# A change to a kernel

A Trainium2 kernel in raw Bass. Each change is traced through the code before it is run; then its result is given, and at the end why.

## The inputs

From the reference program:

~~~python
D_MODEL = 1024
BATCH = 1
SEQ = 256
DEPTH = 1
HEAD_DIM = 64
N_DIFF_HEADS = D_MODEL // 256
DIFF_WIDTH = N_DIFF_HEADS * 2 * HEAD_DIM
N_NAT_HEADS = D_MODEL // 128
NAT_WIDTH = N_NAT_HEADS * HEAD_DIM
MIX_WIDTH = DIFF_WIDTH + NAT_WIDTH
GRID_W = 64
NAT_KH_MAX = 8
NAT_KW = 16
Q_BLOCK = 128
N_EXPERTS = 32
TOP_K = 4
D_FF_EXPERT = D_MODEL
SWIGLU_LIMIT = 7.0
SWIGLU_ALPHA = 1.702
MOE_BLOCK = 128
RMS_EPS = 1e-6
DEPTH_2 = 2
RET_HEADS = 4
RET_DK = 128
RET_DV = 128
RET_CHUNK = 128
ROPE_BASE = 10000.0
NSA_HEADS = 8
NSA_KV_GROUPS = 2
NSA_HPG = NSA_HEADS // NSA_KV_GROUPS
NSA_HD = 64
CMP_BLOCK = 32
CMP_STRIDE = 16
SLC_BLOCK = 64
N_SELECT = 8
FORCED_LOCAL = 2
FORCE_BONUS = 1.0e4
WINDOW = 512
HGRN_HEADS = 8
HGRN_DK = D_MODEL // HGRN_HEADS
HGRN_DV = D_MODEL // HGRN_HEADS
HGRN_CHUNK = 64
D_FF = -(-8 * D_MODEL // (3 * 256)) * 256
EPS = 1e-6
EVEN_IN = sum(EVEN_SIZES)
EVEN_MIX = RET_HEADS * RET_DV + NSA_HEADS * NSA_HD
ODD_IN = sum(ODD_SIZES)
N_ODD = DEPTH_2 // 2
def setup_inputs(seed=0):
    out = dict(first_inputs(seed))
    for name, value in second_inputs(seed + 1).items():
        if name != "x":
            out[name + "_2"] = value
    return out
def setup_inputs(seed=0):
    import zlib
    import numpy as np
    out = dict(_drawn_inputs(seed))
    spreads = {}
    factors = {'g_pre_mix': 3.09,
     'lam_k1': 3.615,
     'lam_q2': 3.624,
     'nat_rpb': 4.28,
     'g_post_ffn': 51.435,
     'b_router': 2.79,
     'b1': 8.0,
     'b2': 8.0,
     'cmp_pos_k_2': 200.0,
     'cmp_pos_v_2': 17.677,
     'hgrn_norm_g_2': 12.876,
     'cmp_w2_k_2': 8.395,
     'norm_mix_g_2': 3.394,
     'norm_ffn_g_2': 5.52,
     'cmp_w1_k_2': 2.951}
    for name, (base, spread) in spreads.items():
        noise = np.random.default_rng([zlib.crc32(name.encode()), seed]).standard_normal(out[name].shape)
        drawn = base * np.exp(spread * noise) if base else spread * noise
        out[name] = __import__('jax').numpy.asarray(drawn.astype(out[name].dtype))
    for name, factor in factors.items():
        out[name] = (out[name] * factor).astype(out[name].dtype)
    return out
~~~

## The kernel

This version passes the check below. Parts that the changes do not touch are left out, as marked.

~~~python
from collections import namedtuple
from contextlib import ExitStack
import numpy as np
import concourse.bass as bass
from concourse import mybir
F32 = mybir.dt.float32
I32 = mybir.dt.int32
U32 = mybir.dt.uint32
ALU = mybir.AluOpType
ACT = mybir.ActivationFunctionType
AX = mybir.AxisListType
P = 128
D = 1024
T = 256
KT = D // P
# ... lines 16 to 31 left out
LIMIT = 7.0
ALPHA = 1.702
# ... lines 34 to 45 left out
PER_EXPERT = 12
# ... lines 47 to 98 left out
N_EARLY = _columns(EARLY, [("ident", P), ("ones", P), ("eps", 2), ("before", P), ("slot", 2 * SLOTS), ("fold", E_N), ("pass_from", ALL_JOBS),
# ... lines 100 to 120 left out
ALL_COLUMNS, TWO_PARTS = (slice(0, 512),), (slice(0, 256), slice(256, 512))
EACH_PRODUCT, LAST_PRODUCTS = ([(name, part) for name in names for part in (TWO_PARTS if name == "P3" else ALL_COLUMNS)]
# ... lines 123 to 146 left out
def shape_constants():
# ... lines 148 to 152 left out
    put(early, EARLY, "ident", np.eye(P))
    put(early, EARLY, "ones", np.ones((P, P)))
# ... lines 155 to 200 left out
masks_built picks_built gathered half_saved xg_ready st_saved hidden hidden_read glu_ready sig_ready act_ready act_turned act_saved
y_saved pass_over b1_even b1_odd squares_added jobs_turned
moe_step job_chunk
# ... lines 204 to 208 left out
class Chain:
    def __init__(self, eng, sem):
        self.eng, self.sem, self.n, self.turn = eng, sem, 0, None
    def value(self):
        return self.n if self.turn is None else self.turn + self.n
    def link(self, ins):
        ins.then_inc(self.sem, 1)
        self.n += 1
        self.eng.wait_ge(self.sem, self.value())
def two_layer_program(nc, x, c, w_ada, b_ada, g_pre_mix, g_post_mix, w_in, w_out, lam_q1, lam_k1, lam_q2,
# ... lines 219 to 222 left out
    with ExitStack() as ctx:
        def sbuf(name, cols, dt=F32, rows=P):
            return ctx.enter_context(nc.sbuf_tensor(name, [rows, cols], dt))
        S = namedtuple("Semaphores", NAMES)(*[ctx.enter_context(nc.semaphore(n)) for n in NAMES])
# ... lines 227 to 230 left out
        sq = sbuf("sq", KT * T)
        mixT = sbuf("mixT", KT * T)
        small = sbuf("small", 1024)
        early_sb = sbuf("early_sb", N_EARLY)
        arena = sbuf("arena", 15900)
# ... lines 236 to 241 stand in the diff
            assert taken[0] <= 1024
            return small[:, taken[0] - cols:taken[0]]
        def const(name):
            return early_sb[:, EARLY[name][0]:EARLY[name][1]]
        ident, ones, before, slot_id, fold, window = (
            const(n) for n in ("ident", "ones", "before", "slot", "fold", "window"))
# ... lines 248 to 287 left out
        xg = region(2048, 2 * KT * SLOTS).rearrange("p (k s) -> p k s", s=2 * SLOTS)
        xg_stage = region(7424, KT * SLOTS).rearrange("p (k s) -> p k s", s=2 * SLOTS)
        act_T = region(3072, 512)
        y_sb = region(3584, 512)
        st_sb = [region(4096 + T * i, T) for i in range(2)]
# ... lines 293 to 300 stand in the diff
        routed = region(9096, TT * E_N).rearrange("p (a e) -> p a e", a=TT)
        logits = region(9160, TT * 36).rearrange("p (a e) -> p a e", a=TT)
        replaced = region(9232, TT * 36).rearrange("p (a e) -> p a e", a=TT)
        top8 = region(9304, TT * 8).rearrange("p (a e) -> p a e", a=TT)
        neg_top, gsum = region(9320, 2), region(9322, 2)
# ... lines 306 to 400 left out
        def _(sp):
# ... lines 402 to 439 left out
            def expert_chunks(e, wait):
                for j in range(PER_EXPERT):
# ... lines 442 to 450 left out
            with sp.Fori(0, E_N - 1) as e:
                last_job = sp.value_load(jobs[0:1, bass.ds(e + (2 * LISTED + 2), 1)], min_val=0, max_val=PER_EXPERT * 48)
                expert_chunks(e + 1, lambda j: sp.wait_ge(S.job_chunk, last_job + (j + 1)))
            sp.wait_ge(S.count_ready, 1)
            last_job = sp.value_load(jobs[0:1, 2 * LISTED + 1:2 * LISTED + 2], min_val=0, max_val=PER_EXPERT * 48)
            column_chunks(C_EIN, even_w_in_2[0], 14, 3352, order=EIN_ORDER,
                          also_free=lambda j: sp.wait_ge(S.job_chunk, last_job + (j + 1)))
# ... lines 458 to 521 left out
        def _(pe):
# ... lines 523 to 526 left out
            def keep_busy(n, home, width=512):
                for _ in range(n):
                    nc.tensor.matmul(home, ident, early_sb[:, 0:width], start=True, stop=True)
            def turn_c():
                pe.wait_ge(S.ident_loaded, 16)
                pe.wait_ge(S.c_loaded, 16)
                nc.tensor.transpose(bank[6][:, 0:KT], rows_c, ident[0:KT, 0:KT]).then_inc(S.c_turned, 1)
            def vector_columns():
                pe.wait_ge(S.vec_loaded, 16 * N_VEC)
                nc.tensor.transpose(bank[5][:, 0:120], rows_a[0:120, :], ident[0:120, 0:120])
                nc.tensor.transpose(bank[5][:, P:P + 2], rows_b[0:2, :], ident[0:2, 0:2])
                for i in range(2):
                    mm = nc.tensor.transpose(bank[5][:, 256 + 32 * i:288 + 32 * i], pos_rows[i], ident[0:32, 0:32])
                mm.then_inc(S.vec_turned, 1)
            def turn_x():
                pe.wait_ge(S.x_loaded, 16)
                for k in range(KT):
                    for a in range(TT):
                        mm = nc.tensor.transpose(bank[k // 2][:, (k % 2) * T + a * P:(k % 2) * T + (a + 1) * P],
                                                 x_tok[:, a, k * P:(k + 1) * P], ident)
                    if k % 2:
                        mm.then_inc(S.x_turned, 1)
            def lam_to_all():
                pe.wait_ge(S.lam_dots, 2)
                nc.tensor.matmul(bank[4][:, 0:2], ones[0:1, :], lam2[0:1, 0:2], start=True, stop=True) \
# ... lines 552 to 563 left out
            def ada_block(n):
# ... lines 565 to 570 left out
                for k in range(KT):
                    g = k % 4
                    mm = nc.tensor.matmul(home[32 * g:32 * g + 32, 256 * (n % 2):256 * (n % 2) + 256], silu_c[:, k, :], w[:, k, :],
                                          start=(n % 2 == 0 and k < 4), stop=(k >= 4), skip_group_check=True)
# ... lines 575 to 582 left out
            def ada_columns(n):
                pe.wait_ge(S.ada_saved, ADA_PAIRS + n + 1)
                for h in range(4):
                    mm = nc.tensor.matmul(ADA_HOME[n][:, 4 * h:4 * h + 4], ada_rows[n + 1][:, h * P:(h + 1) * P],
                                          ident[:, 0:P:32], start=True, stop=True)
# ... lines 588 to 595 left out
            def sum_squares(i, q):
                squares_here(i, q)
                for k in (2 * q, 2 * q + 1):
                    mm = nc.tensor.matmul(bank[6][:, 0:T], ones, sq[:, k * T:(k + 1) * T],
# ... lines 600 to 637 left out
            def turn_attention(u):
# ... lines 639 to 641 left out
                for m in range(1 if u < DIFF_HEADS else 2):
                    for b in range(TT):
                        for a in range(TT):
                            mm = nc.tensor.transpose(
                                bank[4 + m][:, b * T + a * P:b * T + (a + 1) * P],
                                score_sb[u % 2][:, m * 512 + a * T + b * P:m * 512 + a * T + (b + 1) * P], ident)
# ... lines 648 to 664 left out
            def ones_over(src, n, into, ready):
                for j in range(n):
                    mm = nc.tensor.matmul(bank[into + j][:, :], ones, src[:, 512 * j:512 * j + 512],
# ... lines 668 to 694 left out
            def win_part(i, pairs):
                if pairs[0] == 0:
                    arrived(C_WIN + i)
                w = cols(C_WIN + i)
                for k in (k for j in pairs for k in (2 * j, 2 * j + 1)):
                    pe.wait_ge(S.h_ready, k + 1)
                    for half in range(2):
                        mm = nc.tensor.matmul(bank[i][:, half * T:(half + 1) * T], w[:, k, half * P:(half + 1) * P],
                                              hT[:, k * T:(k + 1) * T], start=(k + half == 0), stop=(k == KT - 1),
                                              skip_group_check=True)
                if pairs[-1] == ADA_PAIRS - 1:
# ... lines 706 to 740 left out
            def out_first():
# ... lines 742 to 744 left out
                for n, some in enumerate((range(KT - 1), (KT - 1,))):
                    pe.wait_ge(S.mix_saved, UNITS - 1 + n)
                    for h in range(2):
                        for k in some:
                            mm = nc.tensor.matmul(bank[0][:, h * T:(h + 1) * T], w[:, k, h * P:(h + 1) * P],
                                                  mixT[:, k * T:(k + 1) * T], start=(h == 0 and k == 0), stop=(k == KT - 1),
                                                  skip_group_check=True)
# ... lines 752 to 766 left out
            def turn_mix(j):
                for k in (2 * j, 2 * j + 1):
                    for a in range(TT):
                        mm = nc.tensor.transpose(bank[(4, 2)[k // 4] + a][:, (k % 4) * P:(k % 4 + 1) * P],
                                                 hT[:, k * T + a * P:k * T + (a + 1) * P], ident)
# ... lines 772 to 775 left out
            for j in range(1, N_WOUT):
# ... lines 777 to 779 left out
                if j == 1:
                    for k in range(KT):
                        nc.tensor.matmul(bank[7][0:1, 0:E_N], mod[:, 24 + k:25 + k], router_w[:, k, :],
                                         start=(k == 0), stop=(k == KT - 1), skip_group_check=True)
                    for k in range(KT):
                        g = k % 4
                        nc.tensor.matmul(bank[7][E_N * g:E_N * (g + 1), T:2 * T], router_in[:, k, :], xT[:, k * T:(k + 1) * T],
                                         start=(k < 4), stop=(k >= 4), skip_group_check=True)
                    for a in range(TT):
                        mm = nc.tensor.matmul(bank[7][:, 128 + a:129 + a], rstd[0:1, a * P:(a + 1) * P], ones[0:1, 0:1],
                                              start=True, stop=True, skip_group_check=True)
                    mm.then_inc(S.shift_turned, 1)
                if j == 2:
                    pe.wait_ge(S.shift_row_ready, 1)
                    nc.tensor.matmul(bank[7][:, 0:E_N], ones[0:1, :], shift_row, start=True, stop=True)
# ... lines 795 to 800 left out
            for a in range(TT):
                mm = nc.tensor.transpose(bank[0][:, a * P:(a + 1) * P], sums_sb[:, a * P:(a + 1) * P], ident)
# ... lines 803 to 807 left out
            nc.tensor.matmul(bank[1][:, 0:2 * E_N], before, routed, start=True, stop=False, skip_group_check=True)
            nc.tensor.matmul(bank[1][:, E_N:3 * E_N], ones, routed[:, 0:1, :].broadcast_to([P, 2, E_N]), start=False, stop=False,
                             skip_group_check=True)
            nc.tensor.matmul(bank[1][:, 2 * E_N:3 * E_N], ones, routed[:, 1, :], start=False, stop=True,
                             skip_group_check=True).then_inc(S.ranks_ready, 1)
            keep_busy(1, bank[7])
            def gather(blocks, home):
                for k in blocks:
                    for a in range(TT):
                        mm = nc.tensor.matmul(home[:, (k % 4) * P:(k % 4 + 1) * P], h_tok[:, a, k * P:(k + 1) * P], pick[:, a, :],
                                              start=(a == 0), stop=(a == TT - 1))
                return mm
            def turn_gates(r, value, home):
                pe.wait_ge(S.masks_built, value)
                for a in range(TT):
                    mm = nc.tensor.transpose(home[:, a * P:(a + 1) * P], pick_g[r][:, a, :], ident)
                return mm
            def scatter(r, before, last=False):
                pe.wait_ge(S.y_saved, before)
                pe.wait_ge(S.st_saved, before + 1)
                for t in range(4):
                    for h in range(2):
                        k, half = 4 * h + t, slice(64 * h, 64 * h + 64)
                        mm = nc.tensor.matmul(bank[k // 2][:, (k % 2) * T:(k % 2 + 1) * T],
                                              y_sb[half, t * P:(t + 1) * P], st_sb[r][half, :], start=False, stop=last,
                                              skip_group_check=True)
                return mm
            def chunk_here(weights, j):
                pe.wait_ge(landed[(C_MOE + j) % RING], weights * 16 + 16 * ((C_MOE + j) // RING + 1))
            def first_matrix(weights, r, blocks):
                for k in blocks:
                    chunk_here(weights, k)
                    for q in range(2):
# ... lines 841 to 862 stand in the diff
                    for k in range(2):
                        f = 2 * (j - 8) + k
                        at = (f % 4) * P + (f // 4) * 64
                        for h in range(2):
                            mm = nc.tensor.matmul(bank[7][64 * h:64 * h + 64, :], act_T[:, at:at + 64],
                                                  w[:, k, 512 * h:512 * h + 512], start=(f == 0), stop=(f == 7))
                    mm.then_inc(S.job_chunk, 1)
            def expert(pair, r):
# ... lines 871 to 889 stand in the diff
                        mm = nc.tensor.matmul(home(k), h_tok[:, a, k * P:(k + 1) * P], pick[:, a, SLOTS * n:SLOTS * (n + 1)],
                                              start=(a == 0), stop=(a == TT - 1))
                return mm
            def second_biases():
                pe.wait_ge(S.gates_saved, 1)
                pe.wait_ge(S.count_ready, 1)
                for i in range(2):
                    for g in range(4):
                        rows = slice(E_N * g, E_N * (g + 1))
                        nc.tensor.matmul(bank[g][:, i * T:(i + 1) * T], b2_sb[rows, i * P:(i + 1) * P], gates_T[rows, :],
                                         start=(i == 0), stop=False, skip_group_check=True)
            def first_job():
# ... lines 902 to 908 left out
                first_matrix(0, 0, range(2))
                pe.wait_ge(S.ends_listed, 2)
                for i in range(3):
                    mm = nc.tensor.matmul(bank[1][0:1, P * (i + 1):P * (i + 2)], job_cols[:, i:i + 1], ident, start=True, stop=True)
# ... lines 913 to 915 left out
                    gather_one(0, (2 * n, 2 * n + 1), in_pairs).then_inc(S.first_gathered, 1)
                pe.wait_ge(S.first_saved, 2)
                first_matrix(0, 0, (2, 3))
                pe.wait_ge(S.gates_ready, 1)
# ... lines 920 to 929 stand in the diff
                for a in range(TT):
# ... lines 931 to 944 stand in the diff
            first_job()
            expert(0, 1)
            pe.wait_ge(S.count_ready, 1)
            turns = pe.value_load(jobs[0:1, 2 * LISTED:2 * LISTED + 1], min_val=E_N // 2, max_val=E_N // 2 + 8)
# ... lines 949 to 951 left out
            scatter(1, turns * 2, last=True).then_inc(S.pass_over, 1)
# ... lines 953 to 955 left out
            def turn_to_rows(q):
                pe.wait_ge(S.x_ready, 8 + q + 1)
                for k in (2 * q, 2 * q + 1):
                    for a in range(TT):
                        mm = nc.tensor.transpose(bank[2 + 2 * (k // 4) + a][:, (k % 4) * P:(k % 4 + 1) * P],
                                                 xT[:, k * T + a * P:k * T + (a + 1) * P], ident)
                if q % 2:
                    mm.then_inc(S.tok_turned, 1)
            def turn_gained(layer, j):
# ... lines 965 to 968 left out
                for k in (2 * j, 2 * j + 1):
                    for a in range(TT):
                        mm = nc.tensor.transpose(bank[GAIN_HOME[j % 2] + k % 2][:, a * P:(a + 1) * P],
                                                 x_rows[:, a, k * P:(k + 1) * P], ident)
# ... lines 973 to 1007 left out
            def nsa_score(u):
# ... lines 1009 to 1016 left out
                for h in range(2):
                    half, home = slice(64 * h, 64 * h + 64), bank[2 + h]
# ... lines 1019 to 1022 left out
            def nsa_turn(u):
# ... lines 1024 to 1035 left out
                for h in range(2):
                    for n in range(3):
                        mm = nc.tensor.transpose(bank[4 + h][:, n * P:(n + 1) * P], nsa_s[u % 2][:, h, n * P:(n + 1) * P],
                                                 ident)
# ... lines 1040 to 1072 left out
            def compress_scores():
# ... lines 1074 to 1076 left out
                for h in range(NSA_HEADS):
                    half = slice(64 * (h % 2), 64 * (h % 2) + 64)
# ... lines 1079 to 1083 left out
            def compress_turn(n):
                pe.wait_ge(S.cmp_probs, 1)
                pe.wait_ge(S.turned_saved, UNITS + (CMP_TURN_AT[n] - NSA_FIRST) // NSA_STEP)
                for i in (2 * n, 2 * n + 1):
                    for h in range(2):
                        for a in range(TT):
                            at = (TT * h + a) * P
                            mm = nc.tensor.transpose(bank[4 + i % 2][0:N_CMP, at:at + P], cmp_p[:, 8 * h + TT * i + a, :], ident)
# ... lines 1092 to 1118 left out
            def retention_ssq(p):
# ... lines 1120 to 1122 left out
                nc.tensor.matmul(bank[RET_SSQ_BANK[p]][:, :], ones, ret_sq, start=True, stop=True).then_inc(S.ret_ssq, 1)
# ... lines 1124 to 1150 left out
            def even_out_first():
# ... lines 1152 to 1154 left out
                for n, some in enumerate(((4, 5, 6, 7, 0, 1), (2, 3))):
# ... lines 1156 to 1158 left out
                    for a in range(TT):
                        for k in some:
                            mm = nc.tensor.matmul(bank[0][:, a * T:(a + 1) * T], mixT[:, k * T + a * P:k * T + (a + 1) * P],
                                                  w[:, k, :], start=(a == 0 and k == 4), stop=(k == 3), skip_group_check=True)
# ... lines 1163 to 1167 left out
            def ffn(first, layer):
                n = first
                x_blocks = hT[:, :].rearrange("p (k t) -> p k t", t=T)
                def turn_hidden(i):
# ... lines 1172 to 1174 left out
                    for a in range(TT):
                        for k in range(2):
                            mm = nc.tensor.transpose(bank[7][:, k * T + a * P:k * T + (a + 1) * P],
                                                     ffn_tok[a][:, k * P:(k + 1) * P], ident)
                    mm.then_inc(S.turned, 1)
                def products(i):
# ... lines 1181 to 1184 left out
                    def product(home, x, w, first, ready=None, blocks=range(4)):
                        for k in blocks:
                            if ready:
                                ready(k)
                            mm = nc.tensor.matmul(home, x[:, k, :], w[:, k, :], start=(first and k == 0), stop=(k == 3),
                                                  skip_group_check=True)
# ... lines 1191 to 1206 left out
                    def p3():
# ... lines 1208 to 1211 left out
                        for k in range(4):
                            mm = nc.tensor.matmul(homes[2], ffn_x[3][:, k, :], wb[:, 4 + k, :], start=False, stop=(k == 3),
                                                  skip_group_check=True)
# ... lines 1215 to 1270 left out
                def down_sums():
# ... lines 1272 to 1279 left out
                    for name, part in LAST_PRODUCTS:
                        if layer == 0 and part.start == 256:
                            turn_mixed(1)
                        for c in range(FFN_STEPS - DOWN_LAST, FFN_STEPS):
                            mm = down_product(c, name, part)
                            if part.start == 256 and c < FFN_STEPS - 1:
# ... lines 1286 to 1291 left out
            def turn_mixed(a):
                for half, saved in enumerate((S.y_out_saved, S.y_out_also)):
                    pe.wait_ge(saved, 2 - a)
                    for k in range(4):
                        mm = nc.tensor.transpose(bank[TURN_HOME[a][half]][:, k * P:(k + 1) * P],
                                                 y_block(a, half)[:, k * P:(k + 1) * P], ident)
# ... lines 1298 to 1369 left out
            def pair_product(g, name):
# ... lines 1371 to 1375 left out
                def product(home, x, w, first):
                    for k in range(4):
                        mm = nc.tensor.matmul(home, x[:, k, :], w[:, k, :], start=(first and k == 0), stop=(k == 3),
                                              skip_group_check=True)
# ... lines 1380 to 1410 left out
                for k in range(4):
                    mm = nc.tensor.matmul(homes[2], pair_x[3][:, k, :], wb[:, 4 + k, :], start=False, stop=(k == 3),
                                          skip_group_check=True)
                    if k in (0, 3):
                        mm.then_inc(S.chunk_done, 1)
            def turn_heads(g, a):
                pe.wait_ge(S.hg_mixed, 2 * g + 2 - a)
                for h in range(4):
                    mm = nc.tensor.transpose(bank[MIX_HOME[g][a]][:, h * P:(h + 1) * P],
                                             hg_o[:, a, (4 * g + h) * P:(4 * g + h + 1) * P], ident)
# ... lines 1421 to 1438 left out
            def odd_out_first():
# ... lines 1440 to 1442 left out
                for g, a in ((0, 1), (0, 0), (1, 1), (1, 0)):
                    pe.wait_ge(S.mix_ready, 4 + 2 * g + 1 - a)
                    for k in range(4 * g, 4 * g + 4):
                        if g == 0 and k == 3:
                            turn_heads(1, a)
                        mm = nc.tensor.matmul(bank[0][:, a * T:(a + 1) * T], mixT[:, k * T + a * P:k * T + (a + 1) * P],
                                              w[:, k, :], start=(g == 0 and a == 1 and k == 0), stop=(k == KT - 1),
                                              skip_group_check=True)
# ... lines 1451 to 1461 left out
        def _(act):
            def square(src, q):
                part = slice(512 * q, 512 * q + 512)
                return nc.scalar.activation(sq[:, part], src[:, part], ACT.Square).then_inc(S.sq_ready, 1)
# ... lines 1466 to 1469 left out
            def root(i):
                act.wait_ge(S.ssq_ready, i + 1)
                nc.scalar.activation(rstd[:, :], bank[6][:, 0:T], ACT.Sqrt, bias=eps6, scale=1.0 / D) \
                  .then_inc(S.root_ready, 1)
            def save(j, first, n, *jobs):
                act.wait_ge(S.chunk_done, first + n + 1)
                for dst, a, b, func, scale in jobs:
# ... lines 1477 to 1479 left out
                    ins = nc.scalar.activation(dst, src, func, scale=scale)
# ... lines 1481 to 1530 left out
            for slot in range(WIN_SLOTS + WIN_TAIL):
# ... lines 1532 to 1543 left out
                if slot == SUB_AT:
                    act.wait_ge(S.sub_ssq, 1)
                    nc.scalar.activation(sq[:, 1024:2048], psum[:, 1024:2048], ACT.Sqrt, bias=eps6, scale=1.0 / P) \
                      .then_inc(S.sub_root, 1)
            act.wait_ge(S.mod_ready, 1)
            for j in range(N_WOUT):
                act.wait_ge(S.chunk_done, C_WOUT + j + 1)
                for k in (2 * j, 2 * j + 1):
                    ins = nc.scalar.activation(hT[:, k * T:(k + 1) * T], bank[j % 2][:, (k % 2) * T:(k % 2 + 1) * T], ACT.Copy,
                                               scale=post_scale[:, k:k + 1])
                ins.then_inc(S.mp_ready, 1)
                nc.scalar.activation(sq[:, 512 * j:512 * j + 512], bank[j % 2], ACT.Square).then_inc(S.proj_saved, 1)
            def load_b1(r, row):
                act.dma_start(b1_rows[r][0:P:64], row.rearrange("a (h q n) -> (a q) h n", h=2, q=2)) \
# ... lines 1558 to 1566 left out
            for a in range(TT):
                ins = nc.scalar.activation(tok_rms[:, a:a + 1], tok_v[:, a:a + 1], ACT.Sqrt, bias=tok_x[:, a:a + 1],
                                           scale=tok_r1[:, a:a + 1])
# ... lines 1570 to 1574 left out
            def save_half(r, home, dst):
                for k in range(4):
                    ins = nc.scalar.activation(dst[:, k, :], home[:, k * P:(k + 1) * P], ACT.Identity,
                                               bias=mod[:, 24 + 4 * r + k:25 + 4 * r + k],
                                               scale=pre_scale[:, 8 + 4 * r + k:9 + 4 * r + k])
# ... lines 1580 to 1591 stand in the diff
            def save_one(n, k, home):
                return nc.scalar.activation(xg[:, k, SLOTS * n:SLOTS * (n + 1)], home, ACT.Identity,
                                            bias=mod[:, 24 + k:25 + k], scale=pre_scale[:, 8 + k:9 + k])
            def first_job():
                for n in range(4):
                    act.wait_ge(S.first_gathered, n + 1)
# ... lines 1598 to 1614 stand in the diff
            def expert(pair, r):
# ... lines 1616 to 1626 stand in the diff
                save_y(e)
            first_job()
            act.wait_ge(S.count_ready, 1)
            turns = act.value_load(jobs[0:1, 2 * LISTED:2 * LISTED + 1], min_val=E_N // 2, max_val=E_N // 2 + 8)
            expert(0, 1)
# ... lines 1632 to 1635 left out
            for q in range(4):
                square(psum, q)
            root(1)
            for q in range(4):
                act.wait_ge(S.x_ready, 8 + q + 1)
                for k in (2 * q, 2 * q + 1):
                    nc.scalar.activation(gained_4[:, k * T:(k + 1) * T], xT[:, k * T:(k + 1) * T], ACT.Copy,
                                         scale=cols_a[:, 88 + k:89 + k]).then_inc(S.g_ready, 1)
# ... lines 1644 to 1647 left out
            def save_even(i):
# ... lines 1649 to 1686 left out
                else:
                    save(j, C_EIN, i, (nsa_gate, 0, 48, ACT.Sigmoid, 1.0))
# ... lines 1689 to 1696 left out
            def nsa_save(u):
# ... lines 1698 to 1700 left out
                nc.scalar.activation(nsa_T[u % 2], psum[:, 4 * 512:6 * 512].rearrange("p (h n) -> p h n", h=2)[:, :, 0:384],
# ... lines 1702 to 1718 left out
            def compress_turned(n):
                act.wait_ge(S.cmp_turned, n + 1)
                nc.scalar.activation(cmp_T[:, 4 * n:4 * n + 4, :], tiles(psum[0:N_CMP, 2048:3072]), ACT.Copy) \
# ... lines 1722 to 1732 left out
            def retention_root(p):
                act.wait_ge(S.ret_ssq, p + 1)
                nc.scalar.activation(ret_r[p], bank[RET_SSQ_BANK[p]], ACT.Sqrt, bias=eps5, scale=1.0 / P).then_inc(S.ret_root, 1)
# ... lines 1736 to 1766 left out
            def gain_block(layer, j):
                k = 2 * j + 1
                act.wait_ge(S.x_turned, 4 + 4 * layer + j + 1)
                nc.scalar.activation(hT[:, k * T:(k + 1) * T], bank[GAIN_HOME[j % 2] + 1][:, 0:T], ACT.Copy,
                                     scale=cols_a[:, 104 + 8 * layer + k:105 + 8 * layer + k]).then_inc(S.h_ready, 1)
            def row_squares(layer, pair):
                act.wait_ge(S.proj_saved, 30 + (LAST_IN - 30) * layer + 2 * pair + 2)
                for a in range(TT):
                    if pair:
                        act.wait_ge(S.sq_ready, out_squares_at(layer, a + 1))
                    nc.scalar.activation(junk[a], x_block(a, pair), ACT.Square, scale=D ** -0.5,
# ... lines 1778 to 1785 left out
            def ffn(layer):
# ... lines 1787 to 1789 left out
                for i in range(FFN_STEPS):
# ... lines 1791 to 1805 left out
                    nc.scalar.activation(ffn_g[0], grown, ACT.Silu, scale=ffn_r[:, 0:1]).then_inc(S.ffn_silu, 1)
                    act.wait_ge(S.ffn_sum, sum_at(s, "c21"))
                    nc.scalar.activation(ffn_g[1], ffn_c21, ACT.Silu, scale=ffn_r[:, 1:2]).then_inc(S.ffn_silu, 1)
                save_hidden(FFN_STEPS - 1)
            def down_norm(layer):
# ... lines 1811 to 1813 left out
                def square_sum(n, src):
# ... lines 1815 to 1818 left out
                    nc.scalar.activation(junk[(0, 1, 0, 1, 1)[n]][:, at:at + src.shape[1]], src, ACT.Square, scale=D ** -0.5,
# ... lines 1820 to 1824 left out
                def scaled(n, a, src, dst):
                    nc.scalar.activation(dst, src, ACT.Copy, scale=y_rstd[:, n:n + 1]).then_inc(S.y_out_saved, 1)
# ... lines 1827 to 1843 left out
            def gain_mixed(a):
                act.wait_ge(S.tok_turned, 4 + 2 * (1 - a) + 1)
                for k in range(4):
                    ins = nc.scalar.activation(hT[:, k * T + a * P:k * T + (a + 1) * P], bank[TURN_HOME[a][0]][:, k * P:(k + 1) * P],
                                               ACT.Copy, scale=cols_a[:, 96 + k:97 + k])
# ... lines 1849 to 1851 left out
            def keep_v(j, part):
                save(34 + j, C_OIN, j, (hg_v[:, :, 256 * part:256 * part + 256], 0, 512, ACT.Copy, 1.0))
            keep_v(0, 0)
            for p in range(4):
                pair = slice(2 * p, 2 * p + 2)
                save(35 + 2 * p, C_OIN, 2 * p + 1, (hg_f[:, pair, :], 0, 512, ACT.Sigmoid, 1.0),
                     (hg_k[:, pair, :], 0, 512, ACT.Sigmoid, -1.0))
# ... lines 1859 to 1868 left out
            def gate_heads(g):
                for a in (1, 0):
# ... lines 1871 to 1874 left out
                    nc.scalar.activation(block, block, ACT.Sigmoid).then_inc(S.hg_gated, 1)
            def save_mix(g, a):
                act.wait_ge(S.tok_turned, 8 + 2 * g + 2 - a)
                dst = mixT[:, 4 * T * g:4 * T * (g + 1)].rearrange("p (h t) -> p h t", t=T)[:, :, a * P:(a + 1) * P]
                nc.scalar.activation(dst, bank[MIX_HOME[g][a]].rearrange("p (h t) -> p h t", t=P), ACT.Copy,
                                     scale=cols_b[:, 1:2]).then_inc(S.mix_ready, 1)
            keep_p1(0)
            keep_first(0)
            for p in range(4):
                act.wait_ge(S.hg_out, p + 1)
                nc.scalar.activation(hg_o[:, :, T * p:T * (p + 1)], bank[6 + p % 2].rearrange("p (a n) -> p a n", a=TT), ACT.Copy,
                                     scale=P ** -0.5).then_inc(S.hg_saved, 1)
                act.wait_ge(S.hg_saved, p + 1)
                for a in range(TT):
                    for h in (2 * p, 2 * p + 1):
                        nc.scalar.activation(hg_junk[TT * h + a], hg_o[:, a, h * P:(h + 1) * P], ACT.Square, scale=P ** -0.5,
# ... lines 1891 to 1909 left out
        def _(dve):
# ... lines 1911 to 1923 left out
            V.tensor_reduce(group_sum, ident[:, 0:P:32], AX.X, ALU.add).then_inc(S.c_cleared, 1)
# ... lines 1925 to 1927 left out
            for half in range(2):
                part = slice(64 * half, 64 * half + 64)
                ins = V.tensor_copy(pos_cols[part, :, :],
                                    bank[5][part, 256:320].rearrange("p (i j two) -> p i j two", i=2, two=2)[:, :, :, half])
# ... lines 1932 to 1944 left out
            for i in range(ADA_PAIRS):
                part, (a, b) = slice(512 * i, 512 * i + 512), (2 * i, 2 * i + 2)
                link(V.tensor_tensor(tiles(sq[:, part]), tiles(xT[:, part]), bcast(rstd[:, :], 2), ALU.mult))
# ... lines 1948 to 1998 left out
            def sub_scale(p):
                part = slice(512 * p, 512 * p + 512)
# ... lines 2001 to 2003 left out
                ins = V.scalar_tensor_tensor(out=mixT[:, part], in0=r, scalar=cols_b[:, 0:1], in1=mixT[:, part],
# ... lines 2005 to 2035 left out
            def x_times_mix(j):
                part = slice(512 * j, 512 * j + 512)
                dve.wait_ge(S.mp_ready, j + 1)
                V.tensor_tensor(x_by_m[j % 2], xT[:, part], hT[:, part], ALU.mult).then_inc(S.xm_ready, 1)
# ... lines 2040 to 2081 left out
            def tokens_of(half):
                dve.wait_ge(S.tok_turned, half + 1)
                part = slice(512 * half, 512 * half + 512)
                for a in range(TT):
                    ins = V.scalar_tensor_tensor(out=h_tok[:, a, part], in0=bank[(4, 2)[half] + a], scalar=tok_r1[:, a:a + 1],
                                                 in1=h_tok[:, a, part], op0=ALU.mult, op1=ALU.add)
# ... lines 2088 to 2099 left out
            pick_one(0, slice(0, 1)).then_inc(S.picks_built, 1)
# ... lines 2101 to 2103 left out
            link(V.tensor_tensor_scan(rank_of, ones[:, 0:ALL_JOBS], wanted, 0.0, ALU.mult, ALU.add))
            V.tensor_scalar(jobs[:, 2 * LISTED + 2:2 * LISTED + 2 + E_N],
                            rank_of[0:1, :].rearrange("p (e q) -> p e q", q=PASSES)[:, :, PASSES - 1],
                            float(PER_EXPERT), -float(PER_EXPERT), ALU.mult, ALU.add).then_inc(S.ends_listed, 1)
            tokens_of(1)
            for a in range(TT):
                ins = V.tensor_scalar(diag[:, a * P:(a + 1) * P], ident, tok_r1[:, a:a + 1], None, ALU.mult)
# ... lines 2111 to 2139 left out
                    ins = V.tensor_scalar(pick_g[r][:, a, :], slot_id, pos[:, a, bass.ds(place, 1)],
                                          gate[:, a, bass.ds(column, 1)], ALU.is_equal, ALU.mult)
                ins.then_inc(S.masks_built, 1)
            def place_at(n):
                return dve.value_load(jobs[0:1, bass.ds(n, 1)], min_val=0, max_val=PASSES * E_N)
# ... lines 2145 to 2159 stand in the diff
            V.tensor_copy(jobs[:, 0:2 * LISTED].rearrange("p (i n) -> p i n", i=2),
                          bank[1][0:1, P:3 * P].rearrange("p (i n) -> p i n", i=2)[:, :, 0:LISTED])
            V.tensor_scalar(jobs[:, 2 * LISTED + 1:2 * LISTED + 2], job_cols[0:1, 3:4], 2.0 * PER_EXPERT, -float(PER_EXPERT),
                            ALU.mult, ALU.add)
            V.tensor_copy(jobs[:, 2 * LISTED:2 * LISTED + 1], job_cols[0:1, 3:4]).then_inc(S.count_ready, 1)
# ... lines 2165 to 2171 left out
            dve.wait_ge(S.gathered, 1)
            pick_pair(lambda n: place_at(n + 2))
            dve.wait_ge(S.rstd_saved, 1)
            for q in range(4):
                part = slice(512 * q, 512 * q + 512)
                link(V.tensor_tensor(tiles(hT[:, part]), tiles(hT[:, part]), bcast(rstd[:, :], 2), ALU.mult))
                V.tensor_tensor(xT[:, part], xT[:, part], hT[:, part], ALU.add).then_inc(S.x_ready, 1)
            dve.wait_ge(S.st_turned, 1)
            pick_gates(0, place_at(2), column_at(2))
# ... lines 2181 to 2187 stand in the diff
                        dve.wait_ge(S.gathered, e + 1)
                        pick_pair(lambda n: place_at(i * 2 + (n + 2)))
                    pick_gates(1 - r, place_at(i * 2 + (r + 1)), column_at(i * 2 + (r + 1)))
                    activation(e, moe_chain)
            for q in range(4):
                dve.wait_ge(S.sq_ready, 4 * 1 + q + 1)
                for k in (2 * q, 2 * q + 1):
                    ins = V.tensor_scalar(mixT[:, k * T:(k + 1) * T], psum[:, k * T:(k + 1) * T],
# ... lines 2196 to 2198 left out
            for q in range(4):
                part = slice(512 * q, 512 * q + 512)
                link(V.tensor_tensor(tiles(mixT[:, part]), tiles(mixT[:, part]), bcast(rstd[:, :], 2), ALU.mult))
                V.tensor_tensor(xT[:, part], xT[:, part], mixT[:, part], ALU.add).then_inc(S.x_ready, 1)
# ... lines 2203 to 2210 left out
            def nsa_shift(u):
# ... lines 2212 to 2215 left out
                link(V.scalar_tensor_tensor(
                    out=s, in0=psum[:, 1024:2048].rearrange("p (h n) -> p h n", h=2)[:, :, 0:384],
# ... lines 2218 to 2246 left out
            def compress_weigh():
                dve.wait_ge(S.cmp_exp, 1)
                pairs = cmp_p.rearrange("p n c -> p (n c)").rearrange("p (i m) -> p i m", i=8)
                link(V.tensor_tensor(pairs, pairs, bcast(late_const("cmp_keep"), 8), ALU.mult))
# ... lines 2251 to 2272 left out
            def retention_weigh(p):
                dve.wait_ge(S.ret_scores, p + 1)
                V.tensor_tensor(weighted[p], psum[:, 1024:2048].rearrange("p (h n) -> p h n", n=512)[:, :, 0:384],
                                late_const("decay").rearrange("p (h n) -> p h n", h=RET_HEADS)[:, 2 * p:2 * p + 2, :],
                                ALU.mult).then_inc(S.ret_weighted, 1)
            def retention_scale(p):
                dve.wait_ge(S.ret_root, p + 1)
                link(V.reciprocal(ret_r[p], ret_r[p]))
                part = mixT[:, 512 * p:512 * p + 512]
                link(V.tensor_tensor(part, part, ret_r[p], ALU.mult))
            def retention_gate(p):
                dve.wait_ge(S.proj_saved, 16 + EIN_G[p] + 1)
                part = tiles(mixT[:, 512 * p:512 * p + 512])
                V.tensor_tensor(part, part, ret_g[:, 2 * p:2 * p + 2, :], ALU.mult).then_inc(S.mix_ready, 1)
# ... lines 2287 to 2310 left out
            def add_projection(first, layer, j0, col):
# ... lines 2312 to 2317 left out
                for j in range(4):
                    dve.wait_ge(S.chunk_done, first + j + 1)
                    part = x_rows[:, :, 256 * j:256 * j + 256]
                    V.tensor_tensor(part, part, tiles(bank[(j0 + j) % 2]), ALU.add).then_inc(S.proj_saved, 1)
# ... lines 2322 to 2668 left out
~~~

## The check

Each version is built for the chip and then run in the instruction-level simulator with its race detector on. The run must end, and the outputs must be finite and agree with the reference within bounds. A version can fail by a data race, a semaphore race, a deadlock, NaN or inf, wrong values, a read of memory that it has not written, or a refusal by the build. The simulator fills memory that was never written with NaN and refuses most reads of bytes that still belong to an earlier tile.

## Change 1, to the kernel above

~~~diff
--- before.py
+++ after.py
@@ -236,6 +236,7 @@
         jobs = sbuf("jobs", 2 * LISTED + 2 + E_N, I32, rows=1)
         psum = ctx.enter_context(nc.psum_tensor("psum", [P, 8 * 512], F32))
         bank = [psum[:, 512 * i:512 * i + 512] for i in range(8)]
+        GATE_HOME, ACT_HOME = bank[4][:, T:2 * T], (bank[4][:, 0:T], bank[5][:, T:2 * T])
         taken = [0]
         def carve(cols):
             taken[0] += cols
@@ -293,8 +294,6 @@
         pick = region(4608, TT * 2 * SLOTS).rearrange("p (a s) -> p a s", a=TT)
         pick_g = [region(4864 + 256 * i, TT * 2 * SLOTS).rearrange("p (a s) -> p a s", a=TT) for i in range(2)]
         glu, lin, sig, act_rows = (region(5376 + 512 * i, 512) for i in range(4))
-        hidden_pairs = [t.rearrange("p (q m k) -> p q m k", q=2, k=2) for t in (lin, sig)]
-        act_pairs = act_rows.rearrange("p (q k m) -> p q m k", q=2, k=2)
         b1_rows = [v[:, 0:1024].rearrange("p (h n) -> p h n", h=2) for v in (mixT, sq)]
         pos = region(15140, TT * (PASSES * E_N + 2)).rearrange("p (a e) -> p a e", a=TT)
         gate = region(9028, TT * 34).rearrange("p (a e) -> p a e", a=TT)
@@ -841,22 +840,24 @@
                         for h in range(2):
                             mm = nc.tensor.matmul(bank[4 + q][64 * h:64 * h + 64, :], xg[:, k, SLOTS * r:SLOTS * (r + 1)],
                                                   ring[(C_MOE + k) % RING][:, (2 * h + q) * 512:(2 * h + q + 1) * 512],
-                                                  start=(k == 0), stop=False)
+                                                  start=(k == 0), stop=(k == KT - 1), skip_group_check=True)
+                        if k == KT - 1 and q == 0:
+                            mm.then_inc(S.hidden, 1)
                     mm.then_inc(S.job_chunk, 1)
             def first_bias(pair, r):
                 pe.wait_ge((S.b1_even, S.b1_odd)[r], pair * 16 + 16)
                 for q in range(2):
                     for h in range(2):
-                        mm = nc.tensor.matmul(bank[4 + q][64 * h:64 * h + 64, :], ones[64 * q:64 * q + 1, 0:64],
-                                              b1_rows[r][64 * q:64 * q + 1, h, :], start=False, stop=True)
-                mm.then_inc(S.hidden, 1)
-            def turn_act(e):
-                pe.wait_ge(S.act_ready, e + 1)
-                for t in range(4):
-                    mm = nc.tensor.transpose(bank[4][:, t * P:(t + 1) * P], act_rows[:, t * P:(t + 1) * P], ident)
+                        nc.tensor.matmul(bank[4 + q][64 * h:64 * h + 64, :], ones[64 * q:64 * q + 1, 0:64],
+                                         b1_rows[r][64 * q:64 * q + 1, h, :], start=False, stop=False, skip_group_check=True)
+            def turn_act(e, q):
+                pe.wait_ge(S.act_ready, e * 2 + (q + 1))
+                for t in range(2):
+                    mm = nc.tensor.transpose(ACT_HOME[q][:, t * P:(t + 1) * P], act_rows[:, (2 * q + t) * P:(2 * q + t + 1) * P],
+                                             ident)
                 mm.then_inc(S.act_turned, 1)
-            def second_matrix(weights, e, chunks=range(8, 12)):
-                pe.wait_ge(S.act_saved, e + 1)
+            def second_matrix(weights, e, chunks):
+                pe.wait_ge(S.act_saved, e * 2 + (1 if chunks[-1] == 8 else 2))
                 for j in chunks:
                     chunk_here(weights, j)
                     w = ring[(C_MOE + j) % RING][:, :].rearrange("p (k n) -> p k n", k=2)
@@ -871,19 +872,22 @@
                 e = pair * 2 + r
                 weights = pe.value_load(jobs[0:1, bass.ds(pair * 2 + (LISTED + r), 1)], min_val=0, max_val=E_N - 1)
                 pe.wait_ge(S.xg_ready, pair + 1)
-                pe.wait_ge(S.hidden_read, e)
+                pe.wait_ge(S.hidden_read, e * 2)
                 pe.wait_ge(S.st_saved, e + 1)
-                first_matrix(weights, r, range(KT))
+                first_matrix(weights, r, range(3))
+                scatter(1 - r, e)
                 first_bias(pair, r)
-                scatter(1 - r, e)
+                first_matrix(weights, r, range(3, KT))
                 if r == 0:
                     pe.wait_ge(S.picks_built, pair + 3)
                 pe.wait_ge(S.half_saved, e)
-                gather(range(4 * r, 4 * r + 3), bank[6])
-                turn_act(e)
-                gather((4 * r + 3,), bank[6])
-                turn_gates(1 - r, e + 2, bank[5][:, 0:T]).then_inc(S.gathered, 1)
-                second_matrix(weights, e)
+                gather(range(4 * r, 4 * r + 2), bank[6])
+                turn_act(e, 0)
+                gather(range(4 * r + 2, 4 * r + 4), bank[6])
+                second_matrix(weights, e, (8,))
+                turn_act(e, 1)
+                turn_gates(1 - r, e + 2, GATE_HOME).then_inc(S.gathered, 1)
+                second_matrix(weights, e, (9, 10, 11))
             def gather_one(n, blocks, home):
                 for k in blocks:
                     for a in range(TT):
@@ -920,10 +924,10 @@
                 for a in range(TT):
                     mm = nc.tensor.transpose(bank[2][:, a * P:(a + 1) * P], gate_rows[:, a].rearrange("p g e -> p (g e)"), ident)
                 mm.then_inc(S.gates_turned, 1)
+                first_bias(0, 0)
                 for n in range(2, 4):
                     pe.wait_ge(S.first_saved, n + 1)
                     first_matrix(0, 0, (2 * n, 2 * n + 1))
-                first_bias(0, 0)
                 pe.wait_ge(S.picks_built, 2)
                 gather_one(1, range(KT), lambda k: bank[6][:, SLOTS * k:SLOTS * (k + 1)]).then_inc(S.gathered, 1)
                 pe.wait_ge(S.diag_ready, 1)
@@ -931,14 +935,15 @@
                     mm = nc.tensor.matmul(bank[7][:, a * P:(a + 1) * P], ones, diag[:, a * P:(a + 1) * P],
                                           start=True, stop=True)
                 mm.then_inc(S.rstd_spread, 1)
-                turn_act(0)
-                pe.wait_ge(S.hidden_read, 1)
+                for q in range(2):
+                    turn_act(0, q)
+                pe.wait_ge(S.act_saved, 1)
                 for r in range(2):
-                    mm = turn_gates(r, r + 1, bank[5][:, r * T:(r + 1) * T])
+                    mm = turn_gates(r, r + 1, bank[4][:, r * T:(r + 1) * T])
                 mm.then_inc(S.st_turned, 1)
                 second_biases()
                 pe.wait_ge(S.rstd_saved, 1)
-                second_matrix(0, 0)
+                second_matrix(0, 0, range(8, 12))
                 pe.wait_ge(S.picks_built, 3)
                 pe.wait_ge(S.xg_ready, 1)
                 gather(range(4), bank[6]).then_inc(S.gathered, 1)
@@ -1580,12 +1585,13 @@
                 ins.then_inc(S.half_saved, 1)
             def save_gates(r, home):
                 nc.scalar.activation(st_sb[r], home[:, 0:T], ACT.Copy).then_inc(S.st_saved, 1)
-            def gate_hidden(e):
-                act.wait_ge(S.glu_ready, e + 1)
-                nc.scalar.activation(sig, glu, ACT.Sigmoid, scale=ALPHA).then_inc(S.sig_ready, 1)
-            def save_act(e):
-                act.wait_ge(S.act_turned, e + 1)
-                nc.scalar.activation(act_T, bank[4], ACT.Copy).then_inc(S.act_saved, 1)
+            def gate_hidden(e, q):
+                part = slice(T * q, T * q + T)
+                act.wait_ge(S.glu_ready, e * 2 + (q + 1))
+                nc.scalar.activation(sig[:, part], glu[:, part], ACT.Sigmoid, scale=ALPHA).then_inc(S.sig_ready, 1)
+            def save_act(e, q):
+                act.wait_ge(S.act_turned, e * 2 + (q + 1))
+                nc.scalar.activation(act_T[:, T * q:T * q + T], ACT_HOME[q], ACT.Copy).then_inc(S.act_saved, 1)
             def save_y(e):
                 act.wait_ge(S.job_chunk, e * PER_EXPERT + PER_EXPERT)
                 nc.scalar.activation(y_sb, bank[7], ACT.Copy).then_inc(S.y_saved, 1)
@@ -1598,17 +1604,19 @@
                     for k in (2 * n, 2 * n + 1):
                         ins = save_one(0, k, bank[FIRST_HOME[n]][:, (k % 2) * SLOTS:(k % 2 + 1) * SLOTS])
                     ins.then_inc(S.first_saved, 1)
-                gate_hidden(0)
+                for q in range(2):
+                    gate_hidden(0, q)
                 act.wait_ge(S.rstd_spread, 1)
                 nc.scalar.activation(rstd[:, :], bank[7][:, 0:T], ACT.Copy).then_inc(S.rstd_saved, 1)
-                save_act(0)
+                for q in range(2):
+                    save_act(0, q)
                 act.wait_ge(S.gathered, 1)
                 for k in range(KT):
                     ins = save_one(1, k, bank[6][:, SLOTS * k:SLOTS * (k + 1)])
                 ins.then_inc(S.xg_ready, 1)
                 act.wait_ge(S.st_turned, 1)
                 for r in range(2):
-                    save_gates(r, bank[5][:, r * T:(r + 1) * T])
+                    save_gates(r, bank[4][:, r * T:(r + 1) * T])
                 save_y(0)
                 act.wait_ge(S.gathered, 2)
                 save_half(0, bank[6], xg_stage)
@@ -1616,11 +1624,12 @@
                 e = pair * 2 + r
                 weights = act.value_load(jobs[0:1, bass.ds(pair * 2 + (LISTED + r), 1)], min_val=0, max_val=E_N - 1)
                 load_b1(r, b1[0][bass.ds(weights, 1), :])
-                gate_hidden(e)
-                save_act(e)
+                for q in range(2):
+                    gate_hidden(e, q)
+                    save_act(e, q)
                 act.wait_ge(S.gathered, e + 2)
                 save_half(r, bank[6], (xg_stage, xg[:, 4:8, :])[r])
-                save_gates(1 - r, bank[5])
+                save_gates(1 - r, GATE_HOME)
                 if r == 1:
                     act.wait_ge(S.half_saved, e + 1)
                     nc.scalar.activation(xg[:, 0:4, :], xg_stage, ACT.Copy).then_inc(S.xg_ready, 1)
@@ -2145,15 +2154,23 @@
             def column_at(n):
                 return dve.value_load(jobs[0:1, bass.ds(n + LISTED, 1)], min_val=0, max_val=E_N - 1)
             def activation(e, chain):
-                dve.wait_ge(S.hidden, e + 1)
-                both = psum[:, 4 * 512:6 * 512].rearrange("p (f g) -> p f g", g=2)
-                V.tensor_scalar(glu, both[:, :, 0], LIMIT, None, ALU.min).then_inc(S.glu_ready, 1)
-                V.tensor_scalar(lin, both[:, :, 1], LIMIT, -LIMIT, ALU.min, ALU.max).then_inc(S.hidden_read, 1)
-                dve.wait_ge(S.glu_ready, e + 1)
-                dve.wait_ge(S.hidden_read, e + 1)
-                chain.link(V.scalar_tensor_tensor(out=lin, in0=lin, scalar=1.0, in1=glu, op0=ALU.add, op1=ALU.mult))
-                dve.wait_ge(S.sig_ready, e + 1)
-                V.tensor_tensor(act_pairs, hidden_pairs[0], hidden_pairs[1], ALU.mult).then_inc(S.act_ready, 1)
+                for q in range(2):
+                    part = slice(T * q, T * q + T)
+                    pairs = bank[4 + q].rearrange("p (m k g) -> p g k m", k=2, g=2)
+                    if q == 0:
+                        dve.wait_ge(S.hidden, e + 1)
+                    else:
+                        dve.wait_ge(S.job_chunk, e * PER_EXPERT + KT)
+                    V.tensor_scalar(glu[:, part].rearrange("p (k m) -> p k m", k=2), pairs[:, 0], LIMIT, None, ALU.min) \
+                     .then_inc(S.glu_ready, 1)
+                    V.tensor_scalar(lin[:, part].rearrange("p (k m) -> p k m", k=2), pairs[:, 1], LIMIT, -LIMIT, ALU.min, ALU.max) \
+                     .then_inc(S.hidden_read, 1)
+                    dve.wait_ge(S.glu_ready, e * 2 + (q + 1))
+                    dve.wait_ge(S.hidden_read, e * 2 + (q + 1))
+                    chain.link(V.scalar_tensor_tensor(out=lin[:, part], in0=lin[:, part], scalar=1.0, in1=glu[:, part],
+                                                      op0=ALU.add, op1=ALU.mult))
+                    dve.wait_ge(S.sig_ready, e * 2 + (q + 1))
+                    V.tensor_tensor(act_rows[:, part], lin[:, part], sig[:, part], ALU.mult).then_inc(S.act_ready, 1)
             pick_gates(0, 0, 0)
             dve.wait_ge(S.jobs_turned, 1)
             link(V.tensor_reduce(job_cols[0:1, 3:4], bank[1][0:1, 3 * P:4 * P:2], AX.X, ALU.add))
@@ -2181,7 +2198,7 @@
             activation(1, main_chain)
             moe_chain = Chain(dve, S.moe_step)
             with dve.Fori(1, turns) as i:
-                moe_chain.turn = i * 2 - 2
+                moe_chain.turn = i * 4 - 4
                 for r in range(2):
                     e = i * 2 + r
                     if r == 0:
~~~

### Trace

1. The hunks, in order.
   - Names: `GATE_HOME` is bank 4 columns 256:512. `ACT_HOME` is bank 4 columns 0:256 and bank 5 columns 256:512. The two pair views go.
   - PE `first_matrix`: stops at k=7, and `hidden` is incremented on the q=0 product of k=7. `first_bias` moves into mid-group. `turn_act` and `second_matrix` are halved.
   - PE `expert`: new order, and the `hidden_read` wait becomes `e * 2`.
   - PE `first_job`: bias earlier, gates turned into bank 4, `act_saved` wait 1.
   - ACT: `gate_hidden` and `save_act` per half; gates read from bank 4.
   - DVE: `activation` per half, with q=1 waiting on `job_chunk`; `moe_chain.turn = i * 4 - 4`.

2. Scope. `T` is 256 and `bank` stands one line above the new names. Views only, no storage grows. Other readers of the removed views, if any, would be in left-out lines.

3. Does the accumulation survive the moved bias? For an expert, k=0 has `start=True` for h=0 (partitions 0:64) and h=1 (64:128) in banks 4 and 5. By the Trainium skill's page on PSUM, that clears the bank's bits on the quadrants written. k=1,2 add, the bias adds with `start=False`, and k=3..7 add. `scatter` writes only banks 0 to 3. In the first job k=0..3 precede the bias and k=4..7 follow. The sums contain the same terms, each group starts first, and the changed calls have `skip_group_check=True`.

4. Is `hidden` early? The increment is on `mm` for k=7, q=0, h=1, the last write to bank 4. PE then writes bank 5 while DVE reads bank 4: different banks. For q=1 DVE waits `job_chunk >= e * 12 + 8`. Job 0 reaches 8 with its eighth chunk; job 1 starts at 12 and reaches 20; job 16 starts at 192 and reaches 200. That increment is on the last write to bank 5. All these increments are PE matmuls, which the skill's TensorE page says complete in program order.

5. Layout. Old flat pair index was q*256 + m*2 + k, stored to column q*256 + k*128 + m. New `"p (m k g) -> p g k m"` gives 128·2·2 = 512 columns per bank. `pairs[:, 0]` has shape [P,2,128], k step 2 and m step 4, and lands in column q*256 + k*128 + m. The plain product into `act_rows[:, part]` therefore keeps the old column order. Each `tensor_scalar` has one PSUM input and fp32 data in SBUF as output.

6. Can chunk 8 run on half of `act_T`? j=8 gives f=0,1, so at=0 and 128: columns 0:64 and 128:192, inside 0:256. j=9 gives f=2,3: 256 and 384, so it needs the second half. (8,) waits `act_saved >= 2e+1`; (9,10,11) ends in 11 and waits 2e+2; `range(8, 12)` also waits 2e+2, which is 2 for job 0. ACT may write columns 256:512 while chunk 8 reads below 256: disjoint bytes.

7. Bank 4 within job e. DVE's q=0 reads precede `act_ready` 2e+1, since the product follows waits on `glu_ready` and `hidden_read` 2e+1. `turn_act(e, 0)` waits for it before writing 0:256. ACT's `save_act(e, 0)` then reads bank 4. Could `turn_gates` write `GATE_HOME` in bank 4 during that read? Chunk 8 stands before it on PE and waits for `act_saved` 2e+1, so the read is finished. `save_gates` waits for `gathered` e+2, and the next job's writes wait for `st_saved`.

8. Bank 5. `turn_act(e, 1)` waits `act_ready` 2e+2, after DVE's q=1 reads. `save_act(e, 1)` reads bank 5 while PE turns gates in bank 4. The next `first_matrix` comes after `second_matrix`, which waited 2e+2.

9. First job. The removed `hidden_read` wait had guarded bank 5; gates now go to bank 4. `turn_act(0, 0)` already proved DVE done with bank 4, and `act_saved >= 1` proves the first `save_act` done. ACT may then read bank 5. Gates saved: `st_saved` 2, as job 1 requires with `e + 1`.

10. Does the early bias in the first job deadlock? PE waits `b1_even >= 16` before `first_saved` 3. The visible ACT `first_job` holds no bias load up to `gate_hidden(0, 0)`, which even the old version could reach only past `first_saved` 4; the old hidden completion needed that bias. So the load is queued ahead of `first_job`, and ahead of `first_saved` 1, which PE has passed indirectly through `first_saved` 2. Its issue cannot depend on PE's later products.

11. Loop deadlock, job e. ACT issues `load_b1` first, needing only its own end of e-1, whose `save_y` needs `job_chunk` 12e. PE runs three chunks; `scatter` waits `y_saved` e and `st_saved` e+1, both from e-1; then the bias. Next: DVE glu q=0, ACT sigmoid 0, DVE product 0, PE turn 0, ACT save 0, PE chunk 8. ACT sigmoid 1 follows save 0, DVE product 1 follows, then PE turn 1. PE never needs half 1 before giving half 0, so the chain advances. `masks_built` e+2 comes from `pick_gates`, ahead of `activation` on DVE.

12. Counts. `hidden_read`: two per job, so job e waits 2e: 2 for job 1, 32 for job 16. Links per loop turn: 2 jobs × 2 halves = 4. At i=1 `turn` is 0 and waits are 1 to 4; at i=2 they are 5 to 8; at i=15 they are 57 to 60. Main-chain calls count themselves.

13. Reuse of buffers between jobs. `sig`: ACT has waited `act_turned` of e-1, which follows `act_ready`. `act_rows` and `lin`: DVE waits `hidden` e+1, raised after PE's `turn_act(e-1, 1)`, itself behind `act_ready` 2e. `glu`: linked read, plus `sig_ready`. `act_T`: ACT's `save_y(e-1)` waited for all twelve chunks. Bank 7: chunk 8 follows `save_act(e, 0)`, which follows `save_y(e-1)` on ACT's FIFO. In job 0, `rstd_saved` covers it too.

14. `gathered` is on the gate transpose after all gathers, so rewriting `pick` remains behind them; `st_sb[1-r]` is read by `scatter` before that same increment. Any waits on the doubled semaphores in left-out lines cannot be judged.

15. Weighing: no printed line gives a fault. The riskiest new access is the gate transpose into bank 4 beside ACT's read of its first half, closed by `pe.wait_ge(S.act_saved, e * 2 + (1 if chunks[-1] == 8 else 2))`. The forecast is a pass, with left-out users of the recounted semaphores as the remaining doubt.

Verdict before the run: it passes the check (chance of passing: 86 in 100).

### Result

The version passed the check. It also gave the right result on a Trainium2 chip.

## Why change 1 passed

A near version failed with a data race:

~~~text
PsumBankConflict: PSUM bank conflict (core 0): Activation READ(psum) and the earlier PE WRITE(psum) both use PSUM bank 4, partitions 0-31, and nothing orders them: the earlier instruction is PE instruction #709 and engine Activation is only synchronized with PE instructions through #705.
Prior Instruction I-1502 :  PE Matmult out=[dt.float32@psum_set+2432:[[4096, 128], [1, 128]]] in=[dt.float32@early_sb_set:[[3043, 128], [1, 128]], dt.float32@arena_set+4992:[[15900, 128], [1, 128]]] start_tensor_calc=True stop_tensor_calc=True is_transpose=True tile_size=(128, 128) tile_position=(0, 0) 
[cut]
~~~

From that version to this one:

~~~diff
--- before.py
+++ after.py
@@ -938,6 +938,7 @@
                 for q in range(2):
                     turn_act(0, q)
+                pe.wait_ge(S.act_saved, 1)
                 for r in range(2):
-                    mm = turn_gates(r, r + 1, (GATE_HOME, bank[5][:, 0:T])[r])
+                    mm = turn_gates(r, r + 1, bank[4][:, r * T:(r + 1) * T])
                 mm.then_inc(S.st_turned, 1)
                 second_biases()
@@ -1616,5 +1617,5 @@
                 act.wait_ge(S.st_turned, 1)
                 for r in range(2):
-                    save_gates(r, (GATE_HOME, bank[5])[r])
+                    save_gates(r, bank[4][:, r * T:(r + 1) * T])
                 save_y(0)
                 act.wait_ge(S.gathered, 2)
~~~

The easiest place to break is the first job. PE turns the gates just after `turn_act(0, q)`, while ACT may still be copying the turned halves out of PSUM. `pe.wait_ge(S.act_saved, 1)` holds the gate transposes until `save_act(0, 0)` has read bank 4. Both gate blocks then go to `bank[4][:, r * T:(r + 1) * T]`, so `save_act(0, 1)` may still read bank 5 untouched.

The near version had neither. Its message gives PE writing `psum_set+2432`, which is 4·512 + 256 + 128: the second block of `GATE_HOME`. The input `arena_set+4992` is 4864 + 128, so it is `pick_g[0]`, a = 1. The ACT read is not named; likely it is `save_act(0, 0)` on columns 0:256, whose wait on `act_turned` reaches back only to the first turned half. The columns are disjoint, but the bank and partitions 0-31 are shared.

The message states the ordering rule, and the Trainium skill's PSUM page agrees: two engines must be kept apart by bank and quadrant, not by address. The near version's second gate block in `bank[5][:, 0:T]` had the same exposure to `save_act(0, 1)`, and one wait for `act_saved` 1 would not have closed it. That pair is not run.

The trace in hindsight. The forecast was right. Step 9 decided it: it put the first job's gates in bank 4 behind `act_saved >= 1` and left ACT's later read alone in bank 5. Step 7 closed the same risk for the later jobs, through chunk 8's wait. Step 15 picked that later access as the riskiest, while the near version failed at the one in step 9. 

Step 10 rested on an inference about where the first bias load is issued, which stands in left-out lines; the run ended, so the early bias wait does not hang. Steps 2 and 14 left open other users of the removed views and the doubled semaphores; the passing build and run settle both.

To carry over. When PSUM outputs are moved or an engine's hand-over is split in halves, check for each PE write that every other engine's read of that whole bank and quadrant is already waited for, even when the columns are disjoint. Check the first, separately written job as well as the loop body.
